# A change to a kernel

A Trainium2 kernel in raw Bass. Each change is traced through the code before it is run; then its result is given, and at the end why.

## The inputs

From the reference program:

~~~python
D_MODEL = 1024
BATCH = 1
SEQ = 256
DEPTH = 1
MEM_LEN = 256
CONV_CH = D_MODEL
CONV_K = 31
DIFF_HEADS = D_MODEL // 128
DIFF_HEAD_DIM = 64
DIFF_V_DIM = 2 * DIFF_HEAD_DIM
DIFF_WIDTH = DIFF_HEADS * DIFF_V_DIM
X_HEADS = 4
X_HEAD_DIM = D_MODEL // X_HEADS
X_WIDTH = X_HEADS * X_HEAD_DIM
N_BRANCH = 3
Q_BLOCK = 128
IN_SIZES = (
    2 * CONV_CH,
    CONV_CH,
    DIFF_WIDTH,
    DIFF_WIDTH,
    DIFF_WIDTH,
    DIFF_WIDTH,
    X_WIDTH,
    X_WIDTH,
    N_BRANCH * D_MODEL,
)
IN_COLS = sum(IN_SIZES)
IN_SPLITS = tuple(int(c) for c in np.cumsum(IN_SIZES)[:-1])
D_MIX = D_MODEL
SB_HEADS = 8
SB_HEAD_DIM = 64
D_SB = SB_HEADS * SB_HEAD_DIM
D_RG = D_MIX - D_SB
RG_BLOCKS = 8
RG_BLOCK_DIM = D_RG // RG_BLOCKS
CONV_WIDTH = 4
RG_C = 8.0
D_IN_PROJ = 3 * D_SB + 2 * D_RG
PEER_HEADS = 8
PEER_N_KEYS = 128
PEER_N_EXPERTS = PEER_N_KEYS * PEER_N_KEYS
PEER_D_KEY = 256
PEER_HALF = PEER_D_KEY // 2
PEER_TOPK = 16
TOKEN_CHUNK = 128
EPS = 1e-6
def setup_inputs(seed=0):
    out = dict(first_inputs(seed))
    for name, value in second_inputs(seed + 1).items():
        if name != "x":
            out[name + "_2"] = value
    return out
def setup_inputs(seed=0):
    import zlib
    import numpy as np
    out = dict(_drawn_inputs(seed))
    spreads = {}
    factors = {'mem_norm_g': 7.937,
     'conv_dw_b': 3.051,
     'conv_ln_g': 2.833,
     'conv_ln_b': 5.416,
     'diff_qn_g': 2.732,
     'diff_kn_g': 2.849,
     'lambda_q2': 200.0,
     'x_qn_g': 8.0,
     'x_kn_g': 8.0,
     'q_norm_2': 5.853,
     'k_norm_2': 5.684,
     'rg_b_a_2': 37.653,
     'rg_b_x_2': 23.326,
     'out_norm_sb_2': 12.649,
     'out_norm_rg_2': 13.187,
     'norm_ffn_2': 12.388,
     'lambda_q1': 3.922,
     'diff_subln_g': 3.641}
    for name, (base, spread) in spreads.items():
        noise = np.random.default_rng([zlib.crc32(name.encode()), seed]).standard_normal(out[name].shape)
        drawn = base * np.exp(spread * noise) if base else spread * noise
        out[name] = __import__('jax').numpy.asarray(drawn.astype(out[name].dtype))
    for name, factor in factors.items():
        out[name] = (out[name] * factor).astype(out[name].dtype)
    return out
~~~

## The kernel

This version passes the check below. Parts that the changes do not touch are left out, as marked.

~~~python
from contextlib import ExitStack
from functools import partial
from itertools import chain
import concourse.bass as bass
from concourse import mybir
P = 128
F32 = mybir.dt.float32
F32R = mybir.dt.float32r
U32 = mybir.dt.uint32
ALU = mybir.AluOpType
ACT = mybir.ActivationFunctionType
AX = mybir.AxisListType.X
LN = "natural_log"
LN_EXP, EXP_TANH = "natural_log_exp_and_others", "exp_and_others"
SQRT, GELU_TANH = "sqrt_and_others", "gelu_apprx_tanh_and_others"
T = 256
TT = T // P
D = 1024
KT = D // P
SLOT = 512
PIECE = 256
PIECES = SLOT // PIECE
# ... lines 23 to 36 left out
PEER_KEYS = 128
PEER_TOPK = 16
PEER_SIDES = 2 * PEER_HEADS
# ... lines 40 to 51 left out
VECTOR_AT = {}
# ... lines 53 to 55 left out
class Marks:
# ... lines 57 to 59 left out
    def sem(self, kind):
        if kind not in self.sems:
            self.sems[kind] = self.semaphore(kind)
        return self.sems[kind]
    def mark(self, kind, key=None, *others, by=1):
        value = self.values[kind] = self.values.get(kind, 0) + by
        for name in (("#" + kind, value), (kind, key), *others):
            self.names[name] = kind, value
        return self.sem(kind), by
# ... lines 69 to 73 left out
class Ring:
# ... lines 75 to 77 left out
    def take(self, use, place=None):
        i = self.n % len(self.buffers) if place is None else place
        self.n = i + 1
        self.place[use], self.prior[use], self.holder[i] = i, self.holder[i], use
        return self.buffers[i]
    def ap(self, use):
        return self.buffers[self.place[use]]
    def free(self, use):
        prior = self.prior[use]
        return None if prior is None else (self.name + " free", prior)
# ... lines 88 to 109 left out
    slots, slot = [], {}
# ... lines 111 to 149 left out
    for p, (s, part) in enumerate(pieces):
        s.pieces.append(p)
    return slots, slot, pieces
def build(nc, known, x, mem, vectors, weights, rg_w_a, rg_w_x, norm_ffn, sub_keys_t, experts,
          out):
    with ExitStack() as ctx:
# ... lines 156 to 160 left out
        mark, now, at = marks.mark, marks.now, marks.at
# ... lines 162 to 170 left out
        work = Ring("work", [work_two[:, 0:4 * T], work_one[:, :], work_two[:, 4 * T:8 * T]])
        probs = Ring("probs", [sb(f"probs{i}", [2, 384]) for i in range(2)])
        probs_t = Ring("probs_t", [early_small[:, 640 + i * 512:1152 + i * 512] for i in range(2)])
        ident, ones, ones64, later = (sb(n, [P]) for n in (
# ... lines 175 to 181 left out
            return [sb(f"{name}_{part}", [KT, columns], F32R, space) for part in ("hi", "lo")]
# ... lines 183 to 189 left out
        banks = Ring("bank", [psum(f"bank{i}", 512) for i in range(2)])
# ... lines 191 to 194 left out
        def tiles4(ap):
            return ap.rearrange("p (j t) -> p j t", j=4)
        def flat(ap):
            return ap.rearrange("p k t -> p (k t)")
        def v(name, i=0, n=1):
            first = VECTOR_AT[name][0]
# ... lines 201 to 215 left out
        inv_rms = {name: (cols(2 * TT).rearrange("p (h t) -> p h t", h=2), cols(TT))
# ... lines 217 to 235 left out
        y_tm, x_res, h3 = tm(big[3]), tm(big[5]), tm(big[3])
# ... lines 237 to 239 left out
        keys = big[7][:, :].rearrange("p (s n) -> p s n", s=PEER_SIDES)
# ... lines 241 to 243 left out
        drive, geluT = (tiles4(big[4][:, i * 4 * T:(i + 1) * 4 * T]) for i in range(2))
# ... lines 245 to 250 left out
        SB_GROUPS = {"A": (0, (0, 1, 2, 3)), "B0": (1, (0, 1)), "B1": (1, (2, 3))}
        scores = {(t, i): half_of(flat(conv_acc[:, :, :]).rearrange("p (h n) -> p h n", h=16),
# ... lines 253 to 256 left out
        top_i = small[:, 32:64].bitcast(U32).rearrange("p (s k) -> p s k", s=2)
        top_f = small[:, 64:96].rearrange("p (s k) -> p s k", s=2)
# ... lines 259 to 261 left out
        place_f = [small[:, 192 + 16 * i:208 + 16 * i] for i in range(2)]
# ... lines 263 to 267 left out
        expert = [sel[:, t * 128:(t + 1) * 128].bitcast(U32) for t in range(TT)]
# ... lines 269 to 273 left out
        slots, slot, pieces = weight_slots()
# ... lines 275 to 278 left out
        for use, place in (("x", 0), ("mem", 1), ("diff", 1), ("xg", 1), ("conv", 0), ("y", 1),
                           ("b2", 0), ("mix", 1), ("h3", 0)):
            pairs.take(use, place)
        for use in ("x sq0", "x sq1", "lambda", "th0", "th1", "mem sq0", "mem sq1", "q0", "k0",
                    "q1", "k1", "xq0", "xq1", "xk0", "xk1", "dn0", "dn1", "dg0", "dg1", "xg0",
                    "xg1", "mean", "var0", "var1", "rs", "z0", "z1", "cg0", "cg1", "xp0", "xp1",
                    "cp0", "cp1", "b2 sq0", "b2 sq1", "q2", "k2", "sbA", "sbB0", "mix rg",
                    "sbB1", "mix sA", "mix sB"):
            work.take(use)
        for use in (*(f"d{h}" for h in range(DIFF_HEADS)), *(f"x{h}" for h in range(X_HEADS))):
            probs.take(use)
            probs_t.take(use)
        HEAD_NORMS = {}
# ... lines 292 to 303 left out
        FIRST_UNDER = slot["pq1"].pieces[0]
# ... lines 305 to 325 left out
        heads = [(t, h) for i in range(4) for t in range(TT) for h in (2 * i, 2 * i + 1)]
        picks = [(t, h * PEER_TOPK + j) for t, h in heads for j in range(PEER_TOPK)]
# ... lines 328 to 331 left out
        for g in range(ALL_PICKS):
            UV.take(g)
        HALVED = (ALL_PICKS - 2, ALL_PICKS - 1)
        LAST = ALL_PICKS - 1
        final_sum = {t: max(g for g in range(LAST) if picks[g][0] == t) for t in range(TT)}
        half_rows = experts.rearrange("n (h d) -> (n h) d", h=2)
# ... lines 338 to 343 stand in the diff
        b2_scales, b2_inv = (work.ap("b2 sq1")[:, i * SLOT:i * SLOT + T] for i in range(2))
        b2_inv4 = b2_inv.unsqueeze(1).to_broadcast([P, 4, T])
        def pe(e):
            W = Reached(at)
            def products(s, part):
                unit = units.ap(s.name)
                in_hi, in_lo = pairs.ap(s.pair)
                p = s.pieces[part]
                for wait in W(("lo", p if p else "first half"),
# ... lines 353 to 360 left out
                for a, b in tiles:
                    if s.token_major:
                        k, here, to = (s.order[part * KT // PIECES + a], slice(b * P, (b + 1) * P),
# ... lines 364 to 367 left out
                    else:
                        k, here, to = (s.order[b], slice(a * P, (a + 1) * P),
# ... lines 370 to 373 left out
                    first, final = k == s.order[0], k == s.order[-1]
                    for wait in W(("in_lo", s.pair, k), ("lo", p) if k >= KT // 2 else None):
# ... lines 376 to 518 left out
            def sb_logits(g, place):
                t, some = SB_GROUPS[g]
                unit = units.take(f"sb{g}", place)
                here = slice(t * P, (t + 1) * P)
# ... lines 523 to 554 left out
            def sb_values(g):
                t, some = SB_GROUPS[g]
# ... lines 557 to 584 left out
            def mix_sums(t):
# ... lines 586 to 592 left out
                for wait in W(("added up", "mix rg"), ("added up", name),
# ... lines 594 to 598 left out
            def by_tile(s, part, t, out, ready, first, final, done=()):
                in_hi, in_lo = pairs.ap(s.pair)
                here = slice(t * P, (t + 1) * P)
                w_hi, w_lo = (by_tokens(w) for w in split.ap(s.pieces[part]))
                for wait in W(("lo", s.pieces[part]), ready):
# ... lines 604 to 625 left out
            def turn_tile(t, place):
                name = f"h3 turn{t}"
                unit = units.take(name, place)
                for wait in W(("x2", t), units.free(name), ("ident", None)):
                    e.wait_ge(*wait)
                for half in range(2):
                    for k in range(4 * half, 4 * half + 4):
                        m = e.transpose(unit[:, k * P:(k + 1) * P],
                                        x_res[:, t, k * P:(k + 1) * P], ident[:, :])
                    m.then_inc(*mark("turned", ("h3", t, half)))
            def first_queries(part, t):
                name = ("first queries", t)
                if part == 0:
                    banks.take(name)
                    for wait in W(banks.free(name)):
                        e.wait_ge(*wait)
# ... lines 642 to 665 stand in the diff
                    units.take(("y", t), t)
                unit = units.ap(("y", t))
                for wait in W(("diag", g), ("row", g) if g in HALVED else None,
                              units.free(("y", t)) if first else None):
                    e.wait_ge(*wait)
                for half in range(2):
                    m = e.matmul(unit[:, half * 512:(half + 1) * 512], diag_places[g % 12],
                                 UV.ap(g)[:, D + half * 512:D + (half + 1) * 512],
                                 start=first, stop=g == final_sum[t])
# ... lines 675 to 741 left out
            mix_out("rg", 0, 0, 1)
            sb_values("A")
            mix_out("rg", 0, 1, 2)
# ... lines 745 to 748 left out
            sb_values("B1")
            mix_out("sb", 1, 0)
            mix_out("rg", 1, 0)
            mix_sums(1)
            mix_out("rg", 1, 1)
            turn_tile(0, 1)
# ... lines 755 to 764 stand in the diff
            score(0, [1])
            for g in range(LAST):
                add_value(g)
                i, at_pick = under(g)
                if i and at_pick == 4:
                    units.take(f"pq{i}", 2)
                    groups = products(slot[f"pq{i}"], 0)
                if i and at_pick == 22:
                    groups = products(slot[f"pq{i}"], 1)
# ... lines 774 to 777 left out
                if i and at_pick == 37:
                    score(i)
        def act(e):
            W = Reached(at)
            held = [None]
            def table(*sets):
                if held[0] not in sets:
                    e.preload_act_table_set(sets[0])
                    held[0] = sets[0]
            def hi(p):
                if p < PIECES_ALL:
                    before_it = split.prior[p]
                    for wait in W(("loaded", p),
                                  None if before_it is None else ("piece", before_it)):
                        e.wait_ge(*wait)
                    e.copy(split.ap(p)[0][:, :, :], raw.ap(p)[:, :, :]).then_inc(*mark("hi", p))
            def first_hi(half):
# ... lines 795 to 797 left out
                e.copy(split.ap(0)[0][:, k, :], w_raw[0][:, k, :]).then_inc(
# ... lines 799 to 804 left out
            def inverse_rms(name, src, ready):
                halves, ss = inv_rms[name]
                junk = work.ap(f"{name} sq1")
                for half in range(2):
                    c = slice(half * SLOT, (half + 1) * SLOT)
                    for wait in W(ready(half), work.free(f"{name} sq1"), ("const", None)):
# ... lines 811 to 813 left out
                i.then_inc(*mark("squares", name, ("work free", f"{name} sq1")))
# ... lines 815 to 817 left out
                e.activation(ss, ss, ACT.Sqrt, bias=EPS6, scale=1.0 / D).then_inc(
                    *mark("root", name))
            def scale_tokens(name, dst, src):
                for half in range(2):
# ... lines 822 to 824 left out
                    e.activation(dst[:, 1, c], src[:, 1, c], ACT.Copy,
                                 scale=inv_rms[name][1][:, 1:2]).then_inc(
                        *mark("scaled_act", (name, half), ("scaled", name, half, 1)))
            def turn_input(pair, gain=None, ahead_of=(None, None), halves=range(2)):
                in_hi = pairs.ap(pair)[0]
                for half in halves:
# ... lines 831 to 833 left out
                    for bank in range(2):
# ... lines 835 to 843 left out
                        else:
                            for j in range(2):
                                to = (2 * bank + j) * T
                                e.activation(in_hi[:, k0 + j, :], unit[:, to:to + T], ACT.Copy,
                                             scale=v(gain, k0 + j)).then_inc(
# ... lines 849 to 876 left out
            def head_copy_by_tokens(name):
# ... lines 878 to 880 left out
                if name in ("q2", "k2"):
                    for wait in W(("inverse", "b2")):
                        e.wait_ge(*wait)
                    for t in range(TT):
                        a = e.activation(dst[:, t, :], tm(units.ap(name))[:, t, :], ACT.Copy,
                                         scale=inv_rms["b2"][1][:, t:t + 1])
# ... lines 887 to 906 left out
            def head_roots_by_tokens(name):
# ... lines 908 to 912 left out
                e.activation(head_rms, head_rms, ACT.Ln, bias=EPS6,
                             scale=1.0 / HEAD_NORMS[name][3]).then_inc(*mark("ln", name))
# ... lines 915 to 918 left out
            def head_gains(name):
# ... lines 920 to 923 left out
                for j in range(per_head):
                    a = e.activation(dst[:, j:4:per_head, :], unit[:, j:4:per_head, :], ACT.Copy,
                                     scale=gain[:, j:j + 1])
                a.then_inc(*mark("gained", name, ("normed", name),
                                ("unit free", name + " turn")))
            def log_mean(name, n, mean_over):
# ... lines 930 to 933 left out
                e.activation(sq[:, 0:n], unit[:, 0:n], ACT.Ln, bias=EPS6,
                             scale=1.0 / mean_over).then_inc(
# ... lines 936 to 1018 left out
            def half_tanh(name):
# ... lines 1020 to 1022 left out
                e.activation(work.ap(name)[:, :], units.ap(name)[:, :], ACT.Tanh,
                             scale=0.5).then_inc(*mark("tanh", name))
            def conv_silu(half):
# ... lines 1026 to 1028 left out
                e.activation(tiles4(work.ap(f"z{half}")[:, :]), half_of(conv_acc, half), ACT.Tanh,
                             scale=2.0).then_inc(*mark("tanh", f"z{half}"))
# ... lines 1031 to 1046 left out
            def sb_attended(g):
                t, some = SB_GROUPS[g]
                here = slice(t * P, (t + 1) * P)
# ... lines 1050 to 1068 left out
            def mix_root(t):
# ... lines 1070 to 1074 left out
                e.activation(dst, src, ACT.Sqrt, bias=EPS6, scale=1.0 / D_SB).then_inc(
                    *mark("root", f"mix{t}", ("bank free", f"mix sums{t}")))
            def tile_squares(t):
# ... lines 1078 to 1080 left out
                e.activation(h3[:, t, :], x_res[:, t, :], ACT.Square, accum_out=ss).then_inc(
                    *mark("squares", ("h3", t)))
            def tile_root(t):
                ss = inv_rms["h3"][1][:, t:t + 1]
                table(SQRT)
                for wait in W(("squares", ("h3", t))):
                    e.wait_ge(*wait)
                e.activation(ss, ss, ACT.Sqrt, bias=EPS6, scale=1.0 / D).then_inc(
                    *mark("root", ("h3", t)))
            def turned_tile(t):
                here, unit = slice(t * P, (t + 1) * P), units.ap(f"h3 turn{t}")
                for half in range(2):
                    for wait in W(("turned", ("h3", t, half)), pairs.free("h3")):
                        e.wait_ge(*wait)
                    for k in range(4 * half, 4 * half + 4):
                        a = e.activation(pairs.ap("h3")[0][:, k, here], unit[:, k * P:(k + 1) * P],
# ... lines 1097 to 1131 stand in the diff
                for wait in W(("lowest", head)):
                    e.wait_ge(*wait)
                e.activation(weight[t][:, h * PEER_TOPK:(h + 1) * PEER_TOPK], best, ACT.Exp,
                             bias=lowest[t][:, h:h + 1],
                             accum_out=total[t][:, h:h + 1]).then_inc(*mark("pick_exps", head))
            def spread_value(g):
                t, n = picks[g]
                here = coef[t][:, n:n + 1]
                table(GELU_TANH)
                for wait in W(("dot", g)):
                    e.wait_ge(*wait)
                e.activation(here, here, ACT.Gelu_apprx_tanh).then_inc(*mark("gelu", g))
# ... lines 1144 to 1148 left out
                e.activation(diag_places[g % 12], ident[:, :], ACT.Copy, scale=here).then_inc(
# ... lines 1150 to 1157 left out
            for wait in W(("pool consts", None), ("ident", None)):
                e.wait_ge(*wait)
            e.copy(ident_r[:, :], ident[:, :])
            e.copy(mask_r[:, :], mask).then_inc(*mark("mask_r"))
# ... lines 1162 to 1168 left out
            e.activation(rg_u, rg_u, ACT.Exp, scale=-1.0).then_inc(*mark("lam_exp"))
            for s in slots[:4]:
                ahead(s)
                if s.name[:2] == "ub":
# ... lines 1173 to 1176 left out
                    e.activation(work.ap(f"th{i}")[:, :], units.ap(s.name)[:, :], ACT.Tanh,
                                 scale=0.5).then_inc(
# ... lines 1179 to 1247 left out
            e.activation(work.ap("mean")[:, 0:T], units.ap("mean")[:, 0:T], ACT.Copy,
                         scale=1.0 / D).then_inc(*mark("mean", None, ("unit free", "mean")))
# ... lines 1250 to 1261 left out
            e.activation(rs, units.ap("variance")[:, 0:T], ACT.Ln, bias=EPS5,
                         scale=1.0 / D).then_inc(*mark("ln", "rs", ("unit free", "variance")))
# ... lines 1264 to 1304 left out
            e.activation(inv_rms["b2"][1], inv_rms["b2"][1], ACT.Sqrt, bias=EPS6,
                         scale=1.0 / D).then_inc(*mark("root", "b2"))
            for wait in W(("inverse", "b2"), ("squares", "b2")):
                e.wait_ge(*wait)
            for t in range(TT):
                a = e.activation(b2_scales[:, t * P:(t + 1) * P], ident[:, :], ACT.Copy,
                                 scale=inv_rms["b2"][1][:, t:t + 1])
            a.then_inc(*mark("token scales"))
            def piece(name, part):
                return slot[name].pieces[part]
# ... lines 1315 to 1351 left out
            for wait in W(("g2 scaled", None)):
                e.wait_ge(*wait)
            e.activation(geluT, geluT, ACT.Gelu_apprx_tanh).then_inc(*mark("rg_gelu"))
# ... lines 1355 to 1358 left out
            for wait in W(("slot", "v2"), ("inverse", "b2")):
                e.wait_ge(*wait)
            for t in range(TT):
                a = e.activation(v2_tm[:, t, :], tm(units.ap("v2"))[:, t, :], ACT.Copy,
                                 scale=inv_rms["b2"][1][:, t:t + 1])
# ... lines 1364 to 1373 left out
            hi(piece("w1", 1))
# ... lines 1375 to 1379 left out
            mix_squares("mix sB", mixed[:, 0:4, P:T], [("attended", "sbB1")])
            mix_root(1)
            tile_squares(0)
            hi(piece("pq0", 0))
            turned_tile(0)
            hi(piece("pq0", 1))
# ... lines 1386 to 1404 stand in the diff
                if i and i > 1 and at_pick == 1:
                    hi(piece(f"pq{i}", 0))
                if i and at_pick == 18:
                    hi(piece(f"pq{i}", 1))
                if i and at_pick == 36:
# ... lines 1410 to 1418 left out
        def dve(e):
# ... lines 1420 to 1422 left out
            def lo(p):
                if p < PIECES_ALL:
                    hi_part, lo_part = split.ap(p)
                    for wait in W(("hi", p)):
                        e.wait_ge(*wait)
                    e.tensor_tensor(lo_part[:, :, :], raw.ap(p)[:, :, :],
                                    hi_part[:, :, :].bitcast(F32), ALU.subtract).then_inc(
                        *mark("lo", p))
            def first_lo(half):
                k = slice(half * KT // 2, (half + 1) * KT // 2)
                hi_part, lo_part = split.ap(0)
                for wait in W(("hi", 0 if half else "first half")):
                    e.wait_ge(*wait)
                e.tensor_tensor(lo_part[:, k, :], w_raw[0][:, k, :], hi_part[:, k, :].bitcast(F32),
                                ALU.subtract).then_inc(*mark("lo", 0 if half else "first half"))
# ... lines 1438 to 1531 left out
            def scale_slot(name, dst, kind, *done):
                for wait in W(("slot", name), ("b2 inv", None)):
                    e.wait_ge(*wait)
                e.tensor_tensor(dst, tiles4(units.ap(name)[:, :]), b2_inv4, ALU.mult).then_inc(
                    *mark(kind, name, ("unit free", name), *done))
# ... lines 1537 to 1592 left out
                e.tensor_scalar(top, top, -1.0, None, ALU.mult).then_inc(*mark("tops", name))
# ... lines 1594 to 1624 left out
                e.tensor_scalar(top, top, -1.0, None, ALU.mult).then_inc(*mark("tops", name))
# ... lines 1626 to 1673 left out
            def branch(name, i, which):
                gates, part = columns_of(merge[which], i), columns_of(y_tm, i)
                unit = tm(units.ap(f"{name}{i}"))
                first = name == "dp"
# ... lines 1678 to 1718 left out
            def mix_inverse(t):
                here = mix_inv[:, 3:4] if t else mix_inv[:, 0:3]
# ... lines 1721 to 1723 left out
            def add_out(half, t):
                name = f"{half}{t} out"
                by = (rg_inv if half == "rg" else sb_inv)[t]
                for wait in W(("out", half, t), ("mix inverse", t if half == "sb" else 0),
# ... lines 1728 to 1733 left out
            def turned_tile(t):
                in_hi, in_lo = pairs.ap("h3")
                here, name = slice(t * P, (t + 1) * P), f"h3 turn{t}"
                for half in range(2):
                    for wait in W(("in_hi", ("h3", t, half))):
                        e.wait_ge(*wait)
                    some = range(4 * half, 4 * half + 4)
                    for k in some:
                        i = e.scalar_tensor_tensor(
                            out=in_lo[:, k, here], in0=units.ap(name)[:, k * P:(k + 1) * P],
                            scalar=ffn_gain_cm[:, k:k + 1], in1=in_hi[:, k, here].bitcast(F32),
                            op0=ALU.mult, op1=ALU.subtract)
                    i.then_inc(*mark("in_lo", None, ("in_lo", "h3", (half, t)),
                                     *([("in_lo", "h3", k) for k in some] if t else []),
                                     *([("unit free", name)] if half else [])))
            def tile_inverse(t):
                ss = inv_rms["h3"][1][:, t:t + 1]
                for wait in W(("root", ("h3", t))):
                    e.wait_ge(*wait)
                e.reciprocal(ss, ss).then_inc(*mark("inverse", ("h3", t)))
            def normed_tile(t):
                for wait in W(("inverse", ("h3", t)), ("ffn gain", None)):
                    e.wait_ge(*wait)
                e.scalar_tensor_tensor(
                    out=h3[:, t, :], in0=x_res[:, t, :], scalar=inv_rms["h3"][1][:, t:t + 1],
                    in1=ffn_gain, op0=ALU.mult, op1=ALU.mult).then_inc(*mark("h3", t))
            def top(values, out_s, out_i, eights, *ready):
                for n in eights:
                    c = slice(8 * n, 8 * n + 8)
                    for wait in W(now("choose") if "choose" in marks.values else ("sq", "mix sB"), *ready):
                        e.wait_ge(*wait)
                    if n:
                        e.match_replace(values, out_s[:, 0:8], values, -3.0e38).then_inc(
                            *mark("choose"))
                        for wait in W(now("choose")):
                            e.wait_ge(*wait)
                    e.max(out_s[:, c], values).then_inc(*mark("choose"))
                    for wait in W(now("choose")):
                        e.wait_ge(*wait)
                    e.max_index(out_i[:, c], out_s[:, c], values).then_inc(*mark("choose"))
            def choose(head, eights=(0, 1)):
                t, h = heads[head]
                side_n = 8 * (eights[-1] + 1)
                some = slice(8 * eights[0], side_n)
                n = 8 * len(eights)
                sums = cand[:, 0:side_n * side_n]
# ... lines 1780 to 1795 stand in the diff
                for wait in W(now("choose")):
                    e.wait_ge(*wait)
                if eights[-1]:
                    e.tensor_scalar(lowest[t][:, h:h + 1], best[:, 0:1], -1.0, None,
                                    ALU.mult).then_inc(*mark("choose", None, ("lowest", head)))
                for side, (op, by) in enumerate((
                        (ALU.logical_shift_right, side_n.bit_length() - 1),
                        (ALU.bitwise_and, side_n - 1))):
                    e.tensor_scalar(part_i[side][:, some], pos[:, some], by, None, op).then_inc(
                        *mark("choose"))
                    for wait in W(now("choose")):
                        e.wait_ge(*wait)
                    e.tensor_copy(part_f[:, side, some], part_i[side][:, some]).then_inc(
                        *mark("choose"))
                yield
                for wait in W(now("choose")):
                    e.wait_ge(*wait)
                grid = [P, n, side_n]
                for side in range(2):
                    e.tensor_tensor(both[:, side],
                                    iota16[:, 0:side_n].unsqueeze(1).to_broadcast(grid),
                                    part_f[:, side, some].unsqueeze(2).to_broadcast(grid),
                                    ALU.is_equal).then_inc(*mark("choose"))
                    yield
                for wait in W(now("choose")):
                    e.wait_ge(*wait)
                for side in range(2):
                    e.tensor_tensor(both[:, side], both[:, side],
                                    top_f[:, side, 0:side_n].unsqueeze(1).to_broadcast(grid),
                                    ALU.mult).then_inc(*mark("choose"))
                    yield
                for wait in W(now("choose")):
                    e.wait_ge(*wait)
                for side in range(2):
                    e.tensor_reduce(place_f[side][:, some], both[:, side], AX, ALU.add).then_inc(
                        *mark("choose"))
                    yield
# ... lines 1833 to 1841 stand in the diff
                    n = len(HALVED)
                    e.scalar_tensor_tensor(out=row_f, in0=place_f[0][:, -n:],
                                           scalar=float(PEER_KEYS), in1=place_f[1][:, -n:],
                                           op0=ALU.mult, op1=ALU.add).then_inc(*mark("choose"))
                    for wait in W(now("choose")):
                        e.wait_ge(*wait)
                    e.scalar_tensor_tensor(out=half_row[0], in0=row_f, scalar=1.0, in1=row_f,
                                           op0=ALU.mult, op1=ALU.add)
                    e.scalar_tensor_tensor(out=half_row[1], in0=row_f, scalar=2.0,
                                           in1=ones[:, 0:n], op0=ALU.mult, op1=ALU.add).then_inc(
                        *mark("choose", None, ("half rows", None)))
                if eights[-1]:
                    for wait in W(("pick_exps", head)):
# ... lines 1855 to 1857 left out
            def dot_product(g):
                t, n = picks[g]
                row_u = UV.ap(g)[:, 0:D]
                for wait in W(("row u" if g in HALVED else "row", g), ("h3", t)):
# ... lines 1862 to 1865 left out
            def weigh(g):
                t, n = picks[g]
                h = n // PEER_TOPK
                here = coef[t][:, n:n + 1]
                for wait in W(("gelu", g), ("chosen", g // PEER_TOPK)):
# ... lines 1871 to 2071 left out
            e.reciprocal(ss, ss).then_inc(*mark("inverse", "b2"))
            def piece(name, part):
                return slot[name].pieces[part]
# ... lines 2075 to 2080 left out
            for k in range(RG_WIDTH):
                for j in range(RG_TILES):
                    tap, src = v("conv_w_2", j * RG_WIDTH + k), xr[:, j, k:k + T]
                    done = [("xc", j)] if k == RG_WIDTH - 1 else []
                    for wait in W(*([("rg tap", j, k - 1)] if k else
# ... lines 2086 to 2093 left out
                    s.then_inc(*mark("rg_tap", None, ("rg tap", j, k), *done))
# ... lines 2095 to 2098 left out
            lo(piece("g2", 1))
# ... lines 2100 to 2106 left out
            e.tensor_scalar(gate_r, gate_r, -1.0, 0.0, ALU.mult, ALU.max).then_inc(*mark("rest"))
            head_squares_by_tokens("k2")
            for wait in W(("gates", 1)):
                e.wait_ge(*wait)
            e.scalar_tensor_tensor(out=drive, in0=gate_i, scalar=1.0, in1=xc, op0=ALU.add,
                                   op1=ALU.mult).then_inc(*mark("rg_step", None, ("rg mix", None)))
# ... lines 2113 to 2118 stand in the diff
                                   op1=ALU.mult).then_inc(*mark("rg_step"))
            e.wait_ge(*at(now("rg_step"))[1:])
            for j in range(RG_TILES):
# ... lines 2122 to 2128 stand in the diff
            e.tensor_tensor(half_of(mixed, 1), half_of(mixed, 1), geluT, ALU.mult).then_inc(
                *mark("rg out"))
            lo(piece("w0", 0))
            mix_lo(4, rg_gain, slice(0, T), "rg")
            sb_log_weights("A")
            sb_log_weights("B0")
            sb_suffix("A")
            lo(piece("w1", 0))
            sb_suffix("B0")
            sb_log_weights("B1")
            lo(piece("w0", 1))
            mix_lo(0, sb_gain, slice(0, P), "sA")
            sb_suffix("B1")
            lo(piece("w1", 1))
            mix_inverse(0)
            mix_lo(0, sb_gain, slice(P, T), "sB")
            add_out("rg", 0)
            mix_inverse(1)
            add_out("sb", 0)
# ... lines 2148 to 2164 stand in the diff
                    steps = choose(choose_at[g])
# ... lines 2166 to 2171 stand in the diff
                    add_values(0)
                i, at_pick = under(g)
                if g == 8:
                    normed_tile(1)
                if i and i > 1 and at_pick == 3:
                    lo(piece(f"pq{i}", 0))
                if i and at_pick == 19:
                    lo(piece(f"pq{i}", 1))
# ... lines 2180 to 2183 left out
        def pool(e):
# ... lines 2185 to 2205 left out
            def add_up(name, n):
                a = work.ap(name)
                for wait in W(("sq", name)):
                    e.wait_ge(*wait)
                e.tensor_tensor(a[:, 0:2 * n], a[:, 0:2 * n], a[:, 2 * n:4 * n],
                                ALU.add).then_inc(*mark("pool_step"))
                e.wait_ge(*at(now("pool_step"))[1:])
                e.tensor_tensor(a[:, 0:n], a[:, 0:n], a[:, n:2 * n], ALU.add).then_inc(
# ... lines 2214 to 2220 stand in the diff
                    out=UV.ap(g), out_offset=None, in_=experts,
                    in_offset=bass.IndirectOffsetOnAxis(ap=expert[t][:, n:n + 1], axis=0)
                    ).then_inc(*mark(f"gather{g % len(rows)}", None, ("row", g), by=16))
            def gather_half(g, half):
                i = HALVED.index(g)
                for wait in W(("half rows", None), UV.free(g)):
# ... lines 2227 to 2232 left out
            e.memset(ident[:, :], 0.0).then_inc(*mark("pool_step"))
# ... lines 2234 to 2350 left out
~~~

## The check

Each version is built for the chip and then run in the instruction-level simulator with its race detector on. The run must end, and the outputs must be finite and agree with the reference within bounds. A version can fail by a data race, a semaphore race, a deadlock, NaN or inf, wrong values, a read of memory that it has not written, or a refusal by the build. The simulator fills memory that was never written with NaN and refuses most reads of bytes that still belong to an earlier tile. The race detector takes semaphore waits and drains, with what follows from them, as order. Queue order serves between TensorE's matmuls and transposes, except in the row-tile case below; on another engine it does not order a compute instruction's write after an earlier compute instruction's read, whatever the distance. It also counts as data races, when nothing orders them, two engines on one PSUM bank and 32-partition quadrant, reads included; two matmuls from different row tiles of one tiling mode into one bank and quadrant; and two Pool instructions in which different Q7 cores both read or both write the same 16 partitions, the cores being counted from each operand's start partition. A wait on an engine's compute instruction covers its earlier compute instructions. Most reads of SBUF or PSUM bytes last written under another tensor's name are refused, padding included.

## Change 1, to the kernel above

~~~diff
--- before.py
+++ after.py
@@ -338,6 +338,8 @@
         queries, queries_free = tiles4(work_one[:, :]), ("work free", work.holder[1])
         choose_at = {0: 1, 8: 2, 20: 3,
                      **{PEER_TOPK * (head - 2) + 6: head for head in range(4, len(heads))}}
+        def parts_of(i, t):
+            return (slice(0, 2), slice(2, 4)) if (i, t) == (0, 0) else (slice(0, 4),)
         def under(g):
             i = g // GROUP + 1
             return (i, g % GROUP) if i < 4 else (None, None)
@@ -642,24 +644,28 @@
                 by_tile(slot["pq0"], part, t, banks.ap(name)[:, :], ("in_lo", "h3", (part, t)),
                         part == 0, part == 1, [("slot", ("pq0", t))] if part else ())
             def turn_queries(t):
-                bank = banks.take(("turn queries", t))
-                for wait in W(("queries_tm", t), banks.free(("turn queries", t)), ("ident", None)):
-                    e.wait_ge(*wait)
-                for j in range(4):
-                    m = e.transpose(bank[:, j * P:(j + 1) * P], queries[:, j, t * P:(t + 1) * P],
-                                    ident[:, :])
-                m.then_inc(*mark("queries_turned", t))
+                for n, part in enumerate(parts_of(0, t)):
+                    bank = banks.take(("turn queries", t, n))
+                    for wait in W(("queries_tm", (t, n)), banks.free(("turn queries", t, n)),
+                                  ("ident", None)):
+                        e.wait_ge(*wait)
+                    for j in range(part.start, part.stop):
+                        m = e.transpose(bank[:, j * P:(j + 1) * P],
+                                        queries[:, j, t * P:(t + 1) * P], ident[:, :])
+                    m.then_inc(*mark("queries_turned", (t, n)))
             def score(i, tiles=range(TT)):
                 for t in tiles:
-                    bank = banks.take(("score", i, t))
-                    for wait in W(("queries", (i, t)), ("keys", None),
-                                  banks.free(("score", i, t))):
-                        e.wait_ge(*wait)
-                    for j in range(4):
-                        m = e.matmul(bank[:, j * P:(j + 1) * P],
-                                     queries[:, j, t * P:(t + 1) * P], keys[:, 4 * i + j, :],
-                                     start=True, stop=True)
-                    m.then_inc(*mark("side_scores", (i, t), *([("scored", i)] if t else [])))
+                    for n, part in enumerate(parts_of(i, t)):
+                        bank = banks.take(("score", i, t, n))
+                        for wait in W(("queries", (i, t, n)), ("keys", None),
+                                      banks.free(("score", i, t, n))):
+                            e.wait_ge(*wait)
+                        for j in range(part.start, part.stop):
+                            m = e.matmul(bank[:, j * P:(j + 1) * P],
+                                         queries[:, j, t * P:(t + 1) * P], keys[:, 4 * i + j, :],
+                                         start=True, stop=True)
+                        m.then_inc(*mark("side_scores", (i, t, n),
+                                         *([("scored", i)] if t else [])))
             def add_value(g):
                 t, first = picks[g][0], g == first_pick[picks[g][0]]
                 if first:
@@ -755,10 +761,10 @@
             mix_out("sb", 0, 1, 0)
             mix_out("sb", 1, 1)
             first_queries(0, 0)
-            turn_tile(1, 2)
             first_queries(1, 0)
             turn_queries(0)
             score(0, [0])
+            turn_tile(1, 2)
             first_queries(0, 1)
             first_queries(1, 1)
             turn_queries(1)
@@ -1097,35 +1103,39 @@
                                          ACT.Copy, scale=ffn_gain_cm[:, k:k + 1])
                     a.then_inc(*mark("in_hi", ("h3", t, half)))
             def first_queries_copy(t):
-                here = queries[:, :, t * P:(t + 1) * P]
                 for wait in W(("slot", ("pq0", t)), queries_free):
                     e.wait_ge(*wait)
-                e.copy(here, tiles4(banks.ap(("first queries", t))[:, :])).then_inc(
-                    *mark("queries_tm", t, ("bank free", ("first queries", t))))
+                for n, part in enumerate(parts_of(0, t)):
+                    e.copy(queries[:, part, t * P:(t + 1) * P],
+                           tiles4(banks.ap(("first queries", t))[:, :])[:, part, :]).then_inc(
+                        *mark("queries_tm", (t, n),
+                              *([("bank free", ("first queries", t))] if part.stop == 4 else [])))
             def turned_queries_copy(t):
-                here = queries[:, :, t * P:(t + 1) * P]
-                for wait in W(("queries_turned", t)):
-                    e.wait_ge(*wait)
-                e.copy(here, tiles4(banks.ap(("turn queries", t))[:, :])).then_inc(
-                    *mark("queries", (0, t), ("bank free", ("turn queries", t))))
+                for n, part in enumerate(parts_of(0, t)):
+                    for wait in W(("queries_turned", (t, n))):
+                        e.wait_ge(*wait)
+                    e.copy(queries[:, part, t * P:(t + 1) * P],
+                           tiles4(banks.ap(("turn queries", t, n))[:, :])[:, part, :]).then_inc(
+                        *mark("queries", (0, t, n), ("bank free", ("turn queries", t, n))))
             def score_copies(i, tiles=range(TT)):
                 for t in tiles:
-                    for wait in W(("side_scores", (i, t)), ("inverse", ("h3", t)),
-                                  ("rg out", None) if i == 0 else ("h3", 1),
-                                  ("chosen", heads.index((t, 2 * i - 3))) if i >= 2 else None):
-                        e.wait_ge(*wait)
-                    e.activation(scores[t, i],
-                                 banks.ap(("score", i, t))[:, :].rearrange(
-                                     "p (s n) -> p s n", s=4), ACT.Copy,
-                                 scale=inv_rms["h3"][1][:, t:t + 1]).then_inc(
-                        *mark("side_ready", (i, t), ("bank free", ("score", i, t))))
+                    for n, part in enumerate(parts_of(i, t)):
+                        for wait in W(("side_scores", (i, t, n)), ("inverse", ("h3", t)),
+                                      ("rg out", None) if i == 0 else ("h3", 1),
+                                      ("chosen", heads.index((t, 2 * i - 3))) if i >= 2 else None):
+                            e.wait_ge(*wait)
+                        e.activation(scores[t, i][:, part, :],
+                                     banks.ap(("score", i, t, n))[:, :].rearrange(
+                                         "p (s n) -> p s n", s=4)[:, part, :], ACT.Copy,
+                                     scale=inv_rms["h3"][1][:, t:t + 1]).then_inc(
+                            *mark("side_ready", (i, t, n), ("bank free", ("score", i, t, n))))
             def queries_copy(i):
                 for t in range(TT):
                     c = slice(t * P, (t + 1) * P)
                     for wait in W(("slot", f"pq{i}"), ("scored", i - 1)):
                         e.wait_ge(*wait)
                     e.copy(queries[:, :, c], tiles4(units.ap(f"pq{i}")[:, :])[:, :, c]).then_inc(
-                        *mark("queries", (i, t), *([("unit free", f"pq{i}")] if t else [])))
+                        *mark("queries", (i, t, 0), *([("unit free", f"pq{i}")] if t else [])))
             def choose_exp(head):
                 t, h = heads[head]
                 table(EXP_TANH, LN_EXP)
@@ -1386,19 +1396,20 @@
             tile_root(0)
             tile_squares(1)
             tile_root(1)
-            turned_tile(1)
             first_queries_copy(0)
             turned_queries_copy(0)
             score_copies(0, [0])
+            turned_tile(1)
+            choose_exp(0)
+            table(GELU_TANH)
             first_queries_copy(1)
             turned_queries_copy(1)
             score_copies(0, [1])
-            hi(FIRST_UNDER)
-            choose_exp(0)
-            table(GELU_TANH)
             exp_at = {5: 1, **{g + 9: head for g, head in choose_at.items() if g}}
             for g in range(ALL_PICKS):
                 spread_value(g)
+                if g == 0:
+                    hi(FIRST_UNDER)
                 if g in exp_at:
                     choose_exp(exp_at[g])
                 i, at_pick = under(g)
@@ -1780,16 +1791,26 @@
                 both = onehot[:, :, 0:n, 0:side_n]
                 for side in range(2):
                     top(scores[t, h // 2][:, 2 * (h % 2) + side, :], top_s[:, side, :],
-                        top_i[:, side, :], eights, ("side_ready", (h // 2, t)))
+                        top_i[:, side, :], eights,
+                        ("side_ready", (h // 2, t, h % 2 if (h // 2, t) == (0, 0) else 0)))
                     yield
                 for wait in W(now("choose")):
                     e.wait_ge(*wait)
-                e.tensor_copy(top_f[:, :, some], top_i[:, :, some]).then_inc(*mark("choose"))
+                e.tensor_copy(top_f[:, :, some], top_i[:, :, some]).then_inc(
+                    *mark("choose", None, ("tops", head)))
                 grid = [P, side_n, side_n]
                 e.tensor_tensor(sums.rearrange("p (i j) -> p i j", i=side_n),
                                 top_s[:, 0, 0:side_n].unsqueeze(2).to_broadcast(grid),
                                 top_s[:, 1, 0:side_n].unsqueeze(1).to_broadcast(grid),
                                 ALU.add).then_inc(*mark("choose"))
+                first_alone = head == 0 and eights == (0,)
+                if first_alone:
+                    for wait in W(("tops", head)):
+                        e.wait_ge(*wait)
+                    e.scalar_tensor_tensor(out=expert[t][:, 0:1], in0=top_f[:, 0, 0:1],
+                                           scalar=float(PEER_KEYS), in1=top_f[:, 1, 0:1],
+                                           op0=ALU.mult, op1=ALU.add).then_inc(
+                        *mark("choose", None, ("picked first", head)))
                 yield
                 top(sums, best, pos, eights)
                 yield
@@ -1833,9 +1854,10 @@
                 for wait in W(now("choose")):
                     e.wait_ge(*wait)
                 first = h * PEER_TOPK
-                e.scalar_tensor_tensor(out=expert[t][:, first + some.start:first + some.stop],
-                                       in0=place_f[0][:, some], scalar=float(PEER_KEYS),
-                                       in1=place_f[1][:, some], op0=ALU.mult, op1=ALU.add
+                left = slice(1, some.stop) if first_alone else some
+                e.scalar_tensor_tensor(out=expert[t][:, first + left.start:first + left.stop],
+                                       in0=place_f[0][:, left], scalar=float(PEER_KEYS),
+                                       in1=place_f[1][:, left], op0=ALU.mult, op1=ALU.add
                                        ).then_inc(*mark("choose", None, *(
                                            ("picked", head, n) for n in eights)))
                 if head == len(heads) - 1:
@@ -2113,6 +2135,7 @@
             lo(piece("v2", 0))
             head_scale_by_tokens("q2")
             head_scale_by_tokens("k2")
+            scale_slot("g2", geluT, "scaled slot", ("g2 scaled", None), ("work free", "b2 sq1"))
             for wait in W(("rg mix", None), ("root", "rest")):
                 e.wait_ge(*wait)
             e.scalar_tensor_tensor(out=drive, in0=drive, scalar=0.5, in1=gate_r, op0=ALU.mult,
@@ -2122,7 +2145,6 @@
                 s = e.tensor_tensor_scan(mixed[:, 4 + j, :], decay[:, j, :], drive[:, j, :], 0.0,
                                          ALU.mult, ALU.add)
             s.then_inc(*mark("scan"))
-            scale_slot("g2", geluT, "scaled slot", ("g2 scaled", None), ("work free", "b2 sq1"))
             lo(piece("v2", 1))
             for wait in W(("rg_gelu", None), ("scan", None)):
                 e.wait_ge(*wait)
@@ -2148,17 +2170,16 @@
             add_out("rg", 1)
             lo(piece("pq0", 0))
             turned_tile(0)
+            lo(piece("pq0", 1))
             add_out("sb", 1)
-            lo(piece("pq0", 1))
             tile_inverse(0)
             tile_inverse(1)
-            turned_tile(1)
             for _ in choose(0, (0,)):
                 pass
             normed_tile(0)
+            turned_tile(1)
             for _ in choose(0, (1,)):
                 pass
-            lo(FIRST_UNDER)
             dot_product(0)
             for g in range(ALL_PICKS):
                 if g in choose_at:
@@ -2166,6 +2187,8 @@
                 if g < LAST and g != LAST - 3:
                     dot_product(g + 1)
                 weigh(g)
+                if g == 1:
+                    lo(FIRST_UNDER)
                 if g == LAST - 3:
                     dot_product(g + 1)
                 if g == final_pick[0] + 4:
@@ -2214,7 +2237,8 @@
                     *mark("added up", name))
             def gather(g):
                 t, n = picks[g]
-                for wait in W(("picked", g // PEER_TOPK, g % PEER_TOPK // 8),
+                for wait in W(("picked", g // PEER_TOPK, g % PEER_TOPK // 8) if g else
+                              ("picked first", 0),
                               UV.free(g) if g >= len(rows) else ROW_FREE[g]):
                     e.wait_ge(*wait)
                 e.indirect_dma_start(
~~~

### Trace

1. The diff, hunk by hunk.
- `parts_of`: splits (i, t) = (0, 0) into slices 0:2 and 2:4; all others keep 0:4.
- PE `turn_queries`, `score`: one `banks.take` per part, marks keyed (t, n) and (i, t, n).
- PE order: `turn_tile(1, 2)` moves behind `score(0, [0])`; PSUM unit 2.
- ACT copies: split by part; `queries` columns, `scores[t, i][:, part, :]`, bank-free marks.
- `queries_copy`: key becomes (i, t, 0).
- ACT order: `turned_tile(1)`, `choose_exp(0)` and `hi(FIRST_UNDER)` move.
- DVE `choose`: new `side_ready` key, mark `tops`, new write of `expert[t][:, 0:1]` with mark `picked first`; `left` skips column 0.
- DVE: `scale_slot("g2", ...)` moves ahead of the scan.
- DVE order: `lo(pq0, 1)`, `turned_tile(1)`, `lo(FIRST_UNDER)` move.
- Pool `gather(0)` waits on `picked first`.

2. Bank ring of two, calling the bank of ("first queries", 0) A. Takes in PE order: fq0 A, tq(0,0) B, tq(0,1) A, score(0,0,0) B, score(0,0,1) A, fq1 B, tq(1,0) A, score(0,1,0) B. Each prior has a free mark: fq0 on the copy with `part.stop == 4`, each tq and score on its own copy. tq(0,1) waits for fq0's second copy before writing A, and tq(0,0) writes B while ACT reads A. `banks.free` separates PE and ACT on every bank.

3. `queries` columns for t = 0. The transposes of part 0 read j = 0, 1 after `queries_tm (0,0)`. `turned_queries_copy` overwrites 0:2 after `queries_turned (0,0)`, which follows those reads and ACT's first write. `score` waits on `queries (0,0,n)` and reads only j in its part. Part 1 behaves alike on 2:4. For i ≥ 1, `queries_copy` marks (i, t, 0), matching n = 0. `scored i` still falls on t = 1, last in TensorE order.

4. Score readiness. Head 0 is (0, 0), reading sides 0, 1 with key (0,0,0); head 1 is (0, 1), sides 2, 3, key (0,0,1). Heads (1, 0) and (1, 1) use (0,1,0). Every key is marked by the copy that writes those sides.

5. Cycle between engines at the new order. ACT `score_copies(0,[0])` needs `inverse (h3,0)`, issued on DVE before `choose`. DVE `choose(0,(0,))` then runs. PE `turn_tile(1, 2)` needs `x2` 1, from `add_out("sb", 1)`. ACT `turned_tile(1)` follows, then DVE `turned_tile(1)`, then `choose(0,(1,))` marks `lowest`. ACT `choose_exp(0)` now precedes `first_queries_copy(1)`; it needs only `lowest`, and DVE's final wait on `pick_exps` 0 is met. PE `first_queries(·, 1)` needs `in_lo (h3,(part,1))`, marked before that. `hi(FIRST_UNDER)` follows `spread_value(0)`, which needs `dot 0`, itself after `choose(0,(1,))`. `lo(FIRST_UNDER)` at g = 1 needs that `hi`; PE uses it at `at_pick == 4`, after `add_value(4)`. DVE reaches `weigh(1)` through `gelu 1`, after ACT's `hi`, whose `piece` wait is met by PE before its pick loop. No loop closes in the printed lines.

6. Value of the early expert. `top_f[:, 0, 0] * 128 + top_f[:, 1, 0]` is the pair of the two side maxima. fp32 addition is monotone, so position 0 of `sums` holds the largest sum, and the old path gives the same pair unless a rounding tie picks another position. The form (fp32 inputs, U32 output, SBUF, same partitions) matches `half_row`-style and `expert` writes on VectorE. The read of `top_f` waits on `tops`. Columns 1..7 come from `left`, column 0 from the new instruction, 8..15 from the second pass: the two writes to `expert[0]` are disjoint. `gather(0)` reads column 0 after `picked first`; `gather(1..7)` wait `("picked", 0, 0)`. Who last used `sel` before this earlier write is left out; the write stands behind the same `choose` chain.

7. Neighbours of the new instruction: `W(("tops", head))` covers the `tensor_copy` only, not the `sums` write issued just before. The next `top(sums, ...)` waits `now("choose")`, which is the new instruction's value and covers both. `top_f[:, :, 8:16]` is rewritten in the second pass after many `choose` waits. That leaves it ordered.

8. `turned_tile(1)` on DVE now sits after `normed_tile(0)`. It writes `pairs "h3"` columns 128:256 and reads unit 2 after `in_hi`. `h3 = tm(big[3])` is a different buffer. ACT `tile_squares(1)` writes junk into `h3[:, 1, :]`, untouched by the move. On PE, unit 2 is taken later than before with `units.free(name)`; `pq1` takes place 2 afterwards, with its wait left out, and DVE still marks `unit free`. Nothing new there.

9. `hi(FIRST_UNDER)` and `lo(FIRST_UNDER)` moved later. Rows of `UV` may share space with `raw` buffers through `ROW_FREE`, which is left out. Had a gather depended on `lo FIRST_UNDER`, DVE issues `dot_product(1)` and `dot_product(2)` before it, so only rows 0 to 2 would be at risk; rows later than that would be ordered by name. The printed lines do not show such a dependence.

10. `scale_slot("g2", geluT, ...)` moved earlier. `drive, geluT` are the two halves of `big[4]`, so the write of `geluT` does not overlap `drive`. It waits `slot g2` and `b2 inv`. Before, it followed `e.wait_ge(*at(now("rg_step"))[1:])`, a DVE self-wait covering every earlier DVE instruction. Now it precedes that wait. Does an earlier DVE read of the upper half of `big[4]` stay unordered? The earlier users of that half are left out. Waits already passed on the DVE queue include `("gates", 1)` and those inside `head_scale_by_tokens`, which follow DVE's own head squares through ACT roots, so old readers are covered transitively. Recent DVE reads are `gate_i`, `xc`, `gate_r` and the q2/k2 heads; their homes are not printed. If `xc` or `gate_i` lay under `geluT`, the read in `rg mix` would lack a wait before the write, but the diff places the move just before the `rg mix` wait without showing that alias.

11. Consequences of the earlier marks. `g2 scaled` lets ACT run Gelu on `geluT` sooner; the final multiply still waits `rg_gelu` and `scan`. `work free b2 sq1` fires sooner, on the last reader of `b2_inv4`. Does `slot g2` deadlock? `lo(piece("g2", 1))` is issued earlier on DVE, so PE can finish it; `lo(v2, 0)` already preceded.

12. Weighing. The bank ring, keys and engine orders close on printed lines, and no fault is certain. The riskiest new access is the early `geluT` write, resting on `("slot", name), ("b2 inv", None)` and on waits left out; next is `gather(0)` reading `expert[0][:, 0:1]`, closed by `("picked first", 0)`. The forecast is that the version passes, with a data race at the `geluT` write the leading alternative.

Verdict before the run: it passes the check (chance of passing: 77 in 100).

### Result

The version passed the check. It also gave the right result on a Trainium2 chip.

## Why change 1 passed

A near version failed with a data race:

~~~text
PsumBankConflict: PSUM bank conflict (core 0): Activation READ(bank1) and the earlier PE WRITE(bank1) both use PSUM bank 7, partitions 0-31, and nothing orders them: the earlier instruction is PE instruction #3023 and engine Activation is only synchronized with PE instructions through #3021.
Prior Instruction I-3352 :  PE Matmult out=[dt.float32@bank1_set+384:[[512, 128], [1, 128]]] in=[dt.float32@ident_set:[[128, 128], [1, 128]], dt.float32@work_one_set+768:[[1024, 128], [1, 128]]] start_tensor_calc=True stop_tensor_calc=True is_transpose=True tile_size=(128, 128) tile_position=(0, 0)  update:S[queries_turned]++1
[cut]
~~~

From that version to this one:

~~~diff
--- before.py
+++ after.py
@@ -645,7 +645,7 @@
                         part == 0, part == 1, [("slot", ("pq0", t))] if part else ())
             def turn_queries(t):
-                bank = banks.take(("turn queries", t))
                 for n, part in enumerate(parts_of(0, t)):
-                    for wait in W(("queries_tm", (t, n)), banks.free(("turn queries", t)),
+                    bank = banks.take(("turn queries", t, n))
+                    for wait in W(("queries_tm", (t, n)), banks.free(("turn queries", t, n)),
                                   ("ident", None)):
                         e.wait_ge(*wait)
@@ -656,8 +656,8 @@
             def score(i, tiles=range(TT)):
                 for t in tiles:
-                    bank = banks.take(("score", i, t))
                     for n, part in enumerate(parts_of(i, t)):
+                        bank = banks.take(("score", i, t, n))
                         for wait in W(("queries", (i, t, n)), ("keys", None),
-                                      banks.free(("score", i, t))):
+                                      banks.free(("score", i, t, n))):
                             e.wait_ge(*wait)
                         for j in range(part.start, part.stop):
@@ -1116,7 +1116,6 @@
                         e.wait_ge(*wait)
                     e.copy(queries[:, part, t * P:(t + 1) * P],
-                           tiles4(banks.ap(("turn queries", t))[:, :])[:, part, :]).then_inc(
-                        *mark("queries", (0, t, n),
-                              *([("bank free", ("turn queries", t))] if part.stop == 4 else [])))
+                           tiles4(banks.ap(("turn queries", t, n))[:, :])[:, part, :]).then_inc(
+                        *mark("queries", (0, t, n), ("bank free", ("turn queries", t, n))))
             def score_copies(i, tiles=range(TT)):
                 for t in tiles:
@@ -1127,9 +1126,8 @@
                             e.wait_ge(*wait)
                         e.activation(scores[t, i][:, part, :],
-                                     banks.ap(("score", i, t))[:, :].rearrange(
+                                     banks.ap(("score", i, t, n))[:, :].rearrange(
                                          "p (s n) -> p s n", s=4)[:, part, :], ACT.Copy,
                                      scale=inv_rms["h3"][1][:, t:t + 1]).then_inc(
-                            *mark("side_ready", (i, t, n),
-                                  *([("bank free", ("score", i, t))] if part.stop == 4 else [])))
+                            *mark("side_ready", (i, t, n), ("bank free", ("score", i, t, n))))
             def queries_copy(i):
                 for t in range(TT):
~~~

The split of tile 0 into parts 0:2 and 2:4 lets ScalarE copy part 0 out of PSUM while TensorE is writing part 1. The rule comes from the check and from the Trainium skill, "PSUM — Partial Sum Buffer": two engines on one bank and quadrant at once collide even at disjoint columns, so ordering must go by bank.

The passing version holds because `bank = banks.take(("turn queries", t, n))` stands inside the part loop. The ring of two then gives each part its own bank. `banks.free(("turn queries", t, n))` keeps TensorE out of that bank until the earlier holder's copy has marked it free. `score` does the same with `("score", i, t, n)`.

The near version took one bank for both parts. The message names a transpose into `bank1_set+384` from `work_one_set+768` that updates `queries_turned`. That is j = 3 of t = 0 (3·128 and 3·256), the last transpose of part 1, PE instruction #3023. ScalarE is synchronized only through #3021, two instructions earlier, the end of part 0. The reader is likely the part 0 copy in `turned_queries_copy`, which waits only on `("queries_turned", (t, n))` for n = 0. Message and skill page agree. The shared bank in the near version's `score` has the same flaw (not run).

The trace in hindsight. Step 2 decided it: the eight takes alternate between the two banks, so part 0 and part 1 never share one.

Step 6 miscounts: it lists three writes to `expert[0]` (column 0, columns 1..7, columns 8..15) and then calls them "the two writes"; they are disjoint all the same. Step 7 says that `top_f[:, :, 8:16]` is "rewritten" in the second pass, but head 0's first pass wrote only columns 0:8, and the new instruction reads column 0 alone. Step 9 leaves a call out of its list: "`dot_product(1)` and `dot_product(2)` before it, so only rows 0 to 2". `dot_product(0)` also precedes `lo(FIRST_UNDER)`, and the rows 0 to 2 stand; the list of calls is three, not two.

Steps 6, 8, 9 and 10 rested on left-out lines, and step 11 guessed the last reader of `b2_inv4`. The pass settles these for the checker: the early `geluT` write, ranked riskiest, raised no race, and `ROW_FREE` closed no cycle. The near version shows that the bank sharing of step 2 was the live risk.

To carry over. When a PSUM result is split into parts so that a copy starts before the last matmul or transpose, check that each part takes its own bank or quadrant, or that a wait keeps the copy of one part and the writes of the next apart, and that the free mark follows the last read. Disjoint columns of one bank and quadrant do not separate two engines.
